# Weight splitting for the next layer during the first FFN's tail: high and low parts, the engines that form them, and where they are queued

A Trainium2 kernel in Tile, reviewed for correctness before it was run.

## The reference

~~~python
import jax, jax.numpy as jnp
from jax import lax
import numpy as np
D_MODEL = 1024
BATCH = 1
SEQ = 512
DEPTH = 2
DEC_BATCH = 1
DEC_SEQ = 64
PAST_LEN = 256
CHUNK = 64
N_EVEN = (DEPTH + 1) // 2
N_ODD = DEPTH // 2
A_HEADS = 8
A_HEAD_DIM = 64
A_WIDTH = A_HEADS * A_HEAD_DIM
Q_BLOCK = 2 * CHUNK
B_WIDTH = D_MODEL // 2
B_BLOCKS = 8
B_BLOCK_DIM = B_WIDTH // B_BLOCKS
RG_CONV = 4
RG_C = 8.0
E_SPLITS = (A_WIDTH, 2 * A_WIDTH, 3 * A_WIDTH, 3 * A_WIDTH + A_HEADS, 3 * A_WIDTH + A_HEADS + B_WIDTH)
E_COLS = 3 * A_WIDTH + A_HEADS + 2 * B_WIDTH
C_WIDTH = D_MODEL
C_GROUPS = 8
C_GROUP_DIM = C_WIDTH // C_GROUPS
C_LEN = 2 * CHUNK
D_FF = 2816
FFN_CONV = 3
ALPHA = (2 * DEPTH) ** 0.25
BETA = (8 * DEPTH) ** -0.25
LN_EPS = 1e-5
kernel_name = 'fox_rglru_gmlp_convffn_stream_step'
def layer_norm(x, g, b):
    xf = x.astype(jnp.float32)
    mu = jnp.mean(xf, axis=-1, keepdims=True)
    var = jnp.mean(jnp.square(xf - mu), axis=-1, keepdims=True)
    return ((xf - mu) * lax.rsqrt(var + LN_EPS) * g + b).astype(x.dtype)
def causal_dwconv(x, state, w, b):
    width = w.shape[0]
    t = x.shape[1]
    xp = jnp.concatenate([state.astype(x.dtype), x], axis=1)
    y = b
    for j in range(width):
        y = y + w[j] * xp[:, j:j + t]
    return y, xp[:, -(width - 1):]
def fox_attend(q, k, v, cq, ck, q_pos, k_pos):
    s = jnp.einsum('bqhd,bkhd->bhqk', q, k).astype(jnp.float32) * (A_HEAD_DIM ** -0.5)
    s = s + (jnp.transpose(cq, (0, 2, 1))[..., :, None] - jnp.transpose(ck, (0, 2, 1))[..., None, :])
    mask = k_pos[None, :] <= q_pos[:, None]
    s = jnp.where(mask, s, -jnp.inf)
    p = jax.nn.softmax(s, axis=-1).astype(v.dtype)
    return jnp.einsum('bhqk,bkhd->bqhd', p, v)
def fox_prompt(q, k, v, c):
    bsz, t, h, d = q.shape
    pos = jnp.arange(t)
    def one_block(i):
        start = i * Q_BLOCK
        qb = lax.dynamic_slice_in_dim(q, start, Q_BLOCK, axis=1)
        cb = lax.dynamic_slice_in_dim(c, start, Q_BLOCK, axis=1)
        return fox_attend(qb, k, v, cb, c, start + jnp.arange(Q_BLOCK), pos)
    out = lax.map(one_block, jnp.arange(t // Q_BLOCK))
    return jnp.transpose(out, (1, 0, 2, 3, 4)).reshape(bsz, t, h, d)
def rg_lru(xb, conv_state, h0, conv_w, conv_b, wa, ba, wx, bx, lam):
    xc, conv_new = causal_dwconv(xb, conv_state, conv_w, conv_b)
    bsz, t, _ = xc.shape
    xg = xc.reshape(bsz, t, B_BLOCKS, B_BLOCK_DIM)
    gate_r = jax.nn.sigmoid(jnp.einsum('btnc,ncd->btnd', xg, wa).reshape(bsz, t, B_WIDTH) + ba)
    gate_i = jax.nn.sigmoid(jnp.einsum('btnc,ncd->btnd', xg, wx).reshape(bsz, t, B_WIDTH) + bx)
    log_a = -RG_C * gate_r.astype(jnp.float32) * jax.nn.softplus(-lam.astype(jnp.float32))
    a = jnp.exp(log_a)
    u = jnp.sqrt(-jnp.expm1(2.0 * log_a)) * (gate_i * xc).astype(jnp.float32)
    u = u.at[:, 0].add(a[:, 0] * h0.astype(jnp.float32))
    def combine(left, right):
        a1, b1 = left
        a2, b2 = right
        return a1 * a2, a2 * b1 + b2
    _, h = lax.associative_scan(combine, (a, u), axis=1)
    return h.astype(xb.dtype), conv_new, h[:, -1].astype(xb.dtype)
def even_mixer(x, past, w_in, b_f, rg_conv_w, rg_conv_b, rg_wa, rg_ba, rg_wx, rg_bx, rg_lam, w_out):
    bsz, t, _ = x.shape
    q, k, v, f, xb, gb = jnp.split(x @ w_in, list(E_SPLITS), axis=-1)
    q = q.reshape(bsz, t, A_HEADS, A_HEAD_DIM)
    k = k.reshape(bsz, t, A_HEADS, A_HEAD_DIM)
    v = v.reshape(bsz, t, A_HEADS, A_HEAD_DIM)
    logf = jax.nn.log_sigmoid((f + b_f).astype(jnp.float32))
    cum = jnp.cumsum(logf, axis=1)
    if past is None:
        attn = fox_prompt(q, k, v, cum)
        conv_s = jnp.zeros((bsz, RG_CONV - 1, B_WIDTH), x.dtype)
        h0 = jnp.zeros((bsz, B_WIDTH), jnp.float32)
    else:
        k_c, v_c, lf_c, conv_s, h0 = past
        plen = k_c.shape[1]
        lf_c = lf_c.astype(jnp.float32)
        rev = jnp.flip(jnp.cumsum(jnp.flip(lf_c, 1), axis=1), 1)
        ck = jnp.concatenate([lf_c - rev, cum], axis=1)
        k_all = jnp.concatenate([k_c.astype(k.dtype), k], axis=1)
        v_all = jnp.concatenate([v_c.astype(v.dtype), v], axis=1)
        attn = fox_attend(q, k_all, v_all, cum, ck, plen + jnp.arange(t), jnp.arange(plen + t))
    h, conv_new, h_last = rg_lru(xb, conv_s, h0, rg_conv_w, rg_conv_b, rg_wa, rg_ba, rg_wx, rg_bx, rg_lam)
    y = jnp.concatenate([attn.reshape(bsz, t, A_WIDTH), jax.nn.gelu(gb) * h], axis=-1) @ w_out
    return y, (k, v, logf, conv_new, h_last)
def odd_mixer(x, w_in, sgu_g, sgu_b, sgu_w, sgu_bias, w_out):
    bsz, t, _ = x.shape
    z = jax.nn.gelu(x @ w_in)
    u, v = jnp.split(z, 2, axis=-1)
    v = layer_norm(v, sgu_g, sgu_b)
    length = min(t, C_LEN)
    nc = t // length
    vg = v.reshape(bsz, nc, length, C_GROUPS, C_GROUP_DIM)
    ws = sgu_w[:, :length, :length] * jnp.tril(jnp.ones((length, length), sgu_w.dtype))
    mixed = jnp.einsum('gts,bnsgc->bntgc', ws, vg) + sgu_bias[:, :length].T[None, None, :, :, None]
    y = (u * mixed.reshape(bsz, t, C_WIDTH)) @ w_out
    return y, v
def conv_ffn(x, conv_state, w_up, conv_w, conv_b, w_down):
    hc, new_state = causal_dwconv(x @ w_up, conv_state, conv_w, conv_b)
    g, u = jnp.split(hc, 2, axis=-1)
    return (jax.nn.gelu(g) * u) @ w_down, new_state
def setup_inputs(seed: int = 0) -> dict:
    key = jax.random.key(seed)
    ks = jax.random.split(key, 40)
    nrm = lambda i, shape: jax.random.normal(ks[i], shape, jnp.float32)
    w_in_e = nrm(10, (N_EVEN, D_MODEL, E_COLS)) * D_MODEL ** -0.5
    w_in_e = w_in_e.at[..., 2 * A_WIDTH:3 * A_WIDTH].multiply(BETA)
    u_a = jax.random.uniform(ks[18], (N_EVEN, B_WIDTH), jnp.float32, minval=0.9, maxval=0.999)
    a_base = u_a ** (1.0 / RG_C)
    return {
        'x_prompt': nrm(0, (BATCH, SEQ, D_MODEL)),
        'x_sample': nrm(1, (DEC_BATCH, DEC_SEQ, D_MODEL)),
        'cache_k': nrm(2, (N_EVEN, DEC_BATCH, PAST_LEN, A_HEADS, A_HEAD_DIM)),
        'cache_v': nrm(3, (N_EVEN, DEC_BATCH, PAST_LEN, A_HEADS, A_HEAD_DIM)) * BETA,
        'cache_logf': jax.nn.log_sigmoid(2.0 + nrm(4, (N_EVEN, DEC_BATCH, PAST_LEN, A_HEADS))),
        'state_rglru_conv': nrm(5, (N_EVEN, DEC_BATCH, RG_CONV - 1, B_WIDTH)),
        'state_rglru_h': nrm(6, (N_EVEN, DEC_BATCH, B_WIDTH)) * 0.5,
        'state_ffn_conv': nrm(7, (DEPTH, DEC_BATCH, FFN_CONV - 1, 2 * D_FF)),
        'w_in_e': w_in_e,
        'b_f': 2.0 + 0.1 * nrm(11, (N_EVEN, A_HEADS)),
        'rg_conv_w': nrm(12, (N_EVEN, RG_CONV, B_WIDTH)) * RG_CONV ** -0.5,
        'rg_conv_b': 0.01 * nrm(13, (N_EVEN, B_WIDTH)),
        'rg_wa': nrm(14, (N_EVEN, B_BLOCKS, B_BLOCK_DIM, B_BLOCK_DIM)) * B_BLOCK_DIM ** -0.5,
        'rg_ba': 0.01 * nrm(15, (N_EVEN, B_WIDTH)),
        'rg_wx': nrm(16, (N_EVEN, B_BLOCKS, B_BLOCK_DIM, B_BLOCK_DIM)) * B_BLOCK_DIM ** -0.5,
        'rg_bx': 0.01 * nrm(17, (N_EVEN, B_WIDTH)),
        'rg_lam': jnp.log(a_base) - jnp.log1p(-a_base),
        'w_out_e': nrm(19, (N_EVEN, A_WIDTH + B_WIDTH, D_MODEL)) * (A_WIDTH + B_WIDTH) ** -0.5 * BETA,
        'w_in_o': nrm(20, (N_ODD, D_MODEL, 2 * C_WIDTH)) * D_MODEL ** -0.5,
        'sgu_g': 1.0 + 0.1 * nrm(21, (N_ODD, C_WIDTH)),
        'sgu_b': 0.01 * nrm(22, (N_ODD, C_WIDTH)),
        'sgu_w': nrm(23, (N_ODD, C_GROUPS, C_LEN, C_LEN)) * C_LEN ** -0.5,
        'sgu_bias': 1.0 + 0.1 * nrm(24, (N_ODD, C_GROUPS, C_LEN)),
        'w_out_o': nrm(25, (N_ODD, C_WIDTH, D_MODEL)) * C_WIDTH ** -0.5 * BETA,
        'ln_mix_g': 1.0 + 0.1 * nrm(26, (DEPTH, D_MODEL)),
        'ln_mix_b': 0.01 * nrm(27, (DEPTH, D_MODEL)),
        'ln_ffn_g': 1.0 + 0.1 * nrm(28, (DEPTH, D_MODEL)),
        'ln_ffn_b': 0.01 * nrm(29, (DEPTH, D_MODEL)),
        'ffn_w_up': nrm(30, (DEPTH, D_MODEL, 2 * D_FF)) * D_MODEL ** -0.5,
        'ffn_conv_w': nrm(31, (DEPTH, FFN_CONV, 2 * D_FF)) * FFN_CONV ** -0.5,
        'ffn_conv_b': 0.01 * nrm(32, (DEPTH, 2 * D_FF)),
        'ffn_w_down': nrm(33, (DEPTH, D_FF, D_MODEL)) * D_FF ** -0.5 * BETA,
    }
def reference(x_prompt, x_sample, cache_k, cache_v, cache_logf, state_rglru_conv, state_rglru_h,
              state_ffn_conv, w_in_e, b_f, rg_conv_w, rg_conv_b, rg_wa, rg_ba, rg_wx, rg_bx, rg_lam,
              w_out_e, w_in_o, sgu_g, sgu_b, sgu_w, sgu_bias, w_out_o, ln_mix_g, ln_mix_b,
              ln_ffn_g, ln_ffn_b, ffn_w_up, ffn_conv_w, ffn_conv_b, ffn_w_down):
    xp, xs = x_prompt, x_sample
    kp_l, vp_l, lfp_l, rcp_l, rhp_l = [], [], [], [], []
    ks_l, vs_l, lfs_l, rcs_l, rhs_l = [], [], [], [], []
    fcp_l, fcs_l, sgv_l = [], [], []
    for layer in range(DEPTH):
        if layer % 2 == 0:
            e = layer // 2
            prm = (w_in_e[e], b_f[e], rg_conv_w[e], rg_conv_b[e], rg_wa[e], rg_ba[e],
                   rg_wx[e], rg_bx[e], rg_lam[e], w_out_e[e])
            mp, (kp, vp, lfp, rcp, rhp) = even_mixer(xp, None, *prm)
            past = (cache_k[e], cache_v[e], cache_logf[e], state_rglru_conv[e], state_rglru_h[e])
            ms, (ks_, vs_, lfs, rcs, rhs) = even_mixer(xs, past, *prm)
            kp_l.append(kp); vp_l.append(vp); lfp_l.append(lfp); rcp_l.append(rcp); rhp_l.append(rhp)
            ks_l.append(ks_); vs_l.append(vs_); lfs_l.append(lfs); rcs_l.append(rcs); rhs_l.append(rhs)
        else:
            o = layer // 2
            prm = (w_in_o[o], sgu_g[o], sgu_b[o], sgu_w[o], sgu_bias[o], w_out_o[o])
            mp, _ = odd_mixer(xp, *prm)
            ms, sv = odd_mixer(xs, *prm)
            sgv_l.append(sv)
        xp = layer_norm(ALPHA * xp + mp, ln_mix_g[layer], ln_mix_b[layer])
        xs = layer_norm(ALPHA * xs + ms, ln_mix_g[layer], ln_mix_b[layer])
        fprm = (ffn_w_up[layer], ffn_conv_w[layer], ffn_conv_b[layer], ffn_w_down[layer])
        zero_fc = jnp.zeros((xp.shape[0], FFN_CONV - 1, 2 * D_FF), xp.dtype)
        fp, fcp = conv_ffn(xp, zero_fc, *fprm)
        fs, fcs = conv_ffn(xs, state_ffn_conv[layer], *fprm)
        fcp_l.append(fcp); fcs_l.append(fcs)
        xp = layer_norm(ALPHA * xp + fp, ln_ffn_g[layer], ln_ffn_b[layer])
        xs = layer_norm(ALPHA * xs + fs, ln_ffn_g[layer], ln_ffn_b[layer])
    return (xp, xs,
            jnp.stack(kp_l), jnp.stack(vp_l), jnp.stack(lfp_l),
            jnp.stack(ks_l), jnp.stack(vs_l), jnp.stack(lfs_l),
            jnp.stack(rcp_l), jnp.stack(rhp_l), jnp.stack(rcs_l), jnp.stack(rhs_l),
            jnp.stack(fcp_l), jnp.stack(fcs_l), jnp.stack(sgv_l))
_drawn_inputs = setup_inputs
def setup_inputs(seed=0):
    import zlib
    import numpy as np
    out = dict(_drawn_inputs(seed))
    spreads = {}
    factors = {'cache_k': 5.435,
     'cache_v': 4.163,
     'cache_logf': 8.0,
     'rg_ba': 22.188,
     'rg_bx': 8.0,
     'sgu_b': 5.705,
     'ln_mix_b': 3.843,
     'ln_ffn_b': 3.846,
     'ffn_conv_b': 8.0}
    for name, (base, spread) in spreads.items():
        noise = np.random.default_rng([zlib.crc32(name.encode()), seed]).standard_normal(out[name].shape)
        drawn = base * np.exp(spread * noise) if base else spread * noise
        out[name] = __import__('jax').numpy.asarray(drawn.astype(out[name].dtype))
    for name, factor in factors.items():
        out[name] = (out[name] * factor).astype(out[name].dtype)
    return out
~~~

## The kernel before

This version passed the check below.

Parts that the change does not touch are left out, as marked.

~~~python
from contextlib import ExitStack
import concourse.bass as bass
import concourse.tile as tile
from concourse import mybir
from concourse._compat import with_exitstack
import concourse._compat as _compat
def _warn_once_fixed(msg, *args, **kwargs):
    kwargs.pop("level", None)
    pass
_compat.warn_once_per_call_stack = _warn_once_fixed
_compat.log.warn_once_per_call_stack = _warn_once_fixed
try:
    import concourse.bass as _b
    _b.log.warn_once_per_call_stack = _warn_once_fixed
except Exception:
    pass
FT = mybir.dt.float32
FR = mybir.dt.float32r
I32 = mybir.dt.int32
AF = mybir.ActivationFunctionType
OP = mybir.AluOpType
D = 1024
TP = 512
TS = 64
T = TP + TS
H2 = T // 2
HALF = ((0, H2), (H2, T))
HALF4 = ((256, T), (0, 256))
DFF = 2816
NJ = DFF // 128
PAST = 256
LEAD = 3
ALPHA = 4 ** 0.25
EPS = 1e-5
NEG = -1e30
CHUNKS = ((0, 2), (2, 5), (5, 8), (8, 11), (11, 14), (14, 17), (17, 22))
RING = 5
EC = 2568
DRAW, ACCUM = 0.75, 2.9
DOWNS = {2: [], 3: [6, 7], 4: [2, 4, 7], 5: [2, 4, 6], 6: [1, 3, 6], 7: [1, 3, 5], 21: []}
# ... lines 41 to 45 left out
class Unit:
    def __init__(self, src, slot, nk, width=128):
        self.src, self.slot, self.nk, self.width = src, slot, nk, width
        self.raw = self.hi = self.lo = None
        self.parts = ((0, nk),)
        self.slots = list(range(nk))
class Pair:
    def __init__(self, one, two, j):
        self.one, self.two, self.j = one, two, j
        self.w = None
class Plan:
    PORT, HOP, LAND = 0.62, 0.03, 2.1
    def __init__(self):
        self.ops, self.wrote, self.read = [], {}, {}
    def add(self, eng, took, fn, reads=(), writes=(), port=False, after=(), tag=""):
        i = len(self.ops)
        deps = set(after)
        for r in reads:
            deps.add(self.wrote.get(r, -1))
        for w in writes:
            deps.add(self.wrote.get(w, -1))
            deps.update(self.read.get(w, ()))
        deps.discard(-1)
        for r in reads:
# ... lines 70 to 74 left out
    def dma(self, eng, took, flight, fn, reads=(), writes=(), after=(), tag=""):
        i = len(self.ops)
        self.add(eng, took, fn, reads, list(writes) + [("issued", i)], after=after, tag=tag)
        self.add("DMA", flight, None, list(reads) + [("issued", i)], [("moved", i)], tag=tag)
        self.add(("landing", i), self.LAND, None, list(reads) + [("moved", i)], writes, tag=tag)
        return i
    def order(self):
        ops, n = self.ops, len(self.ops)
        users = [[] for _ in ops]
        for i, o in enumerate(ops):
# ... lines 85 to 94 left out
        for i, o in enumerate(ops):
            queue.setdefault(o[0], []).append(i)
        left = [len(o[3]) for o in ops]
        at, begin, run, t = [0.0] * n, [None] * n, {}, 0.0
        end = [None] * n
        open_, total = set(queue), 0
        while total < n:
            nxt = 1e18
            for e in list(open_):
# ... lines 104 to 107 left out
                for i in q[:1] if e == "PE" else q[:80]:
                    if left[i] == 0:
                        if at[i] <= t + 1e-9:
                            key = at[i] if e == "DMA" else due[i]
                            if c is None or key < best:
                                c, best = i, key
                        else:
                            nxt = min(nxt, at[i] - t)
                if c is not None:
                    q.remove(c)
                    if not q:
                        open_.discard(e)
                    begin[c] = t
                    run[e] = [c, ops[c][1]]
            both = all(e in run and ops[run[e][0]][4] for e in ("DVE", "POOL"))
            rate = {e: self.PORT if both and e in ("DVE", "POOL") else 1.0 for e in run}
            for e, (i, rem) in run.items():
                nxt = min(nxt, rem / rate[e])
# ... lines 126 to 140 left out
    def emit(self):
        for i in self.order():
            if self.ops[i][2] is not None:
                self.ops[i][2]()
@with_exitstack
def stream_step(ctx, tc, I, O):
    nc = tc.nc
    PE, ACT, DVE, POOL = nc.tensor, nc.scalar, nc.vector, nc.gpsimd
    consts = ctx.enter_context(tc.tile_pool(name="consts", bufs=1))
    raws = ctx.enter_context(tc.tile_pool(name="raws", bufs=4))
    wpool = {"A": ctx.enter_context(tc.tile_pool(name="wA", bufs=4)), "B": None}
    big = ctx.enter_context(tc.tile_pool(name="big", bufs=1))
    drams = ctx.enter_context(tc.tile_pool(name="drams", bufs=1, space=bass.MemoryType.DRAM))
    ctx.enter_context(tc.manual_schedule())
    def opened(name, bufs=1, side=None, space=None):
        es = ExitStack()
        kw = {} if space is None else {"space": space}
        p = es.enter_context(tc.tile_pool(name=name, bufs=bufs, side=side, reuse_waits="tile", **kw))
        return es, p
    x = big.tile([128, 8, T], FT, name="x")
    xh = big.tile([128, 8, T], FR, name="xh")
    xl = big.tile([128, 8, T], FR, name="xl")
    units = []
    steps = []
    def add_plain(u):
        units.append(u)
        steps.append(u)
        return u
    def wsrc(w, off, ncols, c0, k0, nk, slot):
        return Unit(dram(w, off + k0 * 128 * ncols + c0, [[ncols, 128], [128 * ncols, nk], [1, 128]]), slot, nk)
    def wunit(*a):
        return add_plain(wsrc(*a))
    def wpair(one, two, j):
        units.extend((one, two))
        return Pair(one, two, j)
    def vunit(w, ncols, c0, k0, slot, width=512):
        u = Unit(dram(w, k0 * 128 * ncols + c0, [[ncols, 128], [128 * ncols, 2], [1, width]]), slot, 2, width)
        return add_plain(u)
    def weight_list():
        w = I["w_in_e"]
        E = {}
# ... lines 182 to 189 left out
        def ffn_units(layer):
            up, down = {}, {}
            w = I["ffn_w_up"]
            def src(j, s, slot):
                return (w, layer * D * 2 * DFF, 2 * DFF, s * DFF + 128 * j, 0, 8, slot)
            for j in range(2):
                up[j] = [wunit(*src(j, s, "B")) for s in range(2)]
# ... lines 197 to 200 left out
            for c, (j0, j1) in enumerate(CHUNKS):
                for m in range(8):
                    u = down[c, m] = wsrc(I["ffn_w_down"], layer * DFF * D, D, 128 * m, j0, j1 - j0, None)
                    u.slots = [j % RING for j in range(j0, j1)]
                    if c == len(CHUNKS) - 1:
                        units.append(u)
            Fs.append((up, down, tmp))
# ... lines 208 to 214 left out
        for m in range(4, 8):
            Od["u"][m] = wunit(w, 0, 2 * D, 128 * m, 0, 8, "A")
        Od["out"] = [wunit(I["w_out_o"], 0, D, 128 * m, 0, 8, "A") for m in range(8)]
        ffn_units(1)
        return E, Fs, Od
    E, Fs, Od = weight_list()
    st = {"dma": 0, "step": 0, "freed": 0}
    live = {"A": 0, "B": 0}
    def dma_next():
        while st["dma"] < min(len(units), st["freed"] + 4):
            u = units[st["dma"]]
            st["dma"] += 1
            u.raw = raws.tile([128, 1040], FT, name="raw")
            if u.src is not None:
                for k0, k1 in u.parts:
                    nc.sync.dma_start(u.raw[:, k0 * u.width:k1 * u.width].rearrange("p (k c) -> p k c", k=k1 - k0),
                                      u.src[:, k0:k1])
            if st["step"] == 0:
                break
    def free_raw(n):
        st["freed"] += n
        dma_next()
    def wtiles(slot):
        p = wpool[slot]
        cols = 1040 if slot == "A" else 1024
        return p.tile([128, cols], FR, name="whi" + slot), p.tile([128, cols], FR, name="wlo" + slot)
    def step_next():
        if st["step"] >= len(steps):
            return False
        u = steps[st["step"]]
        if u.raw is None or wpool[u.slot] is None or live[u.slot] >= 4:
            return False
        st["step"] += 1
        live[u.slot] += 1
        split(u)
        return True
    def split(u):
        u.hi, u.lo = wtiles(u.slot)
        for i in range(len(u.parts) if u.parts[1:] == () else 1):
            split_part(u, i)
        free_raw(1)
    def split_part(u, i):
        c = slice(u.parts[i][0] * u.width, u.parts[i][1] * u.width)
        ACT.activation(u.hi[:, c], u.raw[:, c], AF.Copy)
        DVE.tensor_sub(u.lo[:, c], u.raw[:, c], u.hi[:, c])
    def pump(n=1):
        for _ in range(n):
            if not step_next():
                break
    def need(us):
        while any(u.hi is None for u in us):
            assert step_next()
    def retire(us):
        for u in us:
            live[u.slot] -= 1
    e0s, e0 = opened("ev0", side="left")
    mones = e0.tile([128, 128], FT, name="mones")
    DVE.memset(mones, 1.0 / D)
    mone = consts.tile([128, 8], FT, name="mone")
    DVE.memset(mone, 1.0 / D)
    jp = e0.tile([128, 384], I32, name="jp")
    POOL.iota(jp, pattern=[[1, 384]], base=0, channel_multiplier=-1)
    ident = consts.tile([128, 128], FT, name="ident")
    DVE.tensor_scalar(ident, jp[:, :128], 0.0, None, op0=OP.is_equal)
    evs, ev = opened("ev", side="right")
    les, lpool = opened("xload", side="right")
    xt = []
    def load_x(t):
        n = 128 if t < 4 else TS
        tl = lpool.tile([128, D], FT, name=f"xt{t}")
        src = dram(I["x_prompt"], t * 128 * D, [[D, 128], [1, D]]) if t < 4 else dram(I["x_sample"], 0, [[D, TS], [1, D]])
        nc.sync.dma_start(tl[:n], src)
        xt.append(tl)
    for u in units[:2]:
        u.parts = ((0, 4), (4, 8))
    load_x(0)
    load_x(1)
    dma_next()
    load_x(2)
    dma_next()
    load_x(3)
    load_x(4)
    dma_next()
    dma_next()
    ones = e0.tile([128, 512], FT, name="ones")
    DVE.memset(ones, 1.0)
    mone4 = consts.tile([128, 8], FR, name="mone4")
    DVE.tensor_scalar(mone4, mone, 4.0, None, op0=OP.mult)
    nmone4 = consts.tile([128, 8], FR, name="nmone4")
    DVE.tensor_scalar(nmone4, mone, -4.0, None, op0=OP.mult)
    nhalf = consts.tile([128, 8], FT, name="nhalf")
    DVE.memset(nhalf, -0.5)
    cmask = ev.tile([128, 128], FT, name="cmask")
# ... lines 308 to 310 left out
    vec = consts.tile([128, 112], FT, name="vec")
    VO = {}
    bf = e0.tile([128, 8], FT, name="bf")
    POOL.dma_start(bf, dram(I["b_f"], 0, [[0, 128], [1, 8]]))
    rows0 = e0.tile([112, 128], FT, name="rows0")
# ... lines 316 to 322 left out
    tri = e0.tile([128, 384], FT, name="tri")
    DVE.tensor_scalar(tri, jp, 128.0, None, op0=OP.is_lt)
    vecF = [consts.tile([128, 264], FT, name=f"vecF{l}") for l in range(2)]
    rowsF = {}
    def load_rowsF(l):
        w, b, s = I["ffn_conv_w"], I["ffn_conv_b"], I["state_ffn_conv"]
        t = [e0.tile([88, 128], FT, name=f"rowsF{l}{i}") for i in range(3)]
# ... lines 330 to 338 left out
    def mmbank():
        name, n = ps["mm"]
        return ps["p"].tile([128, 512], FT, name=name, bufs=n)
    def auxbank():
        return ps["p"].tile([128, 512], FT, name="aux", bufs=2)
    cut = {"h": HALF}
    def triplet(bank, u, k, h, l, half, first, last):
        a, b = cut["h"][half]
        w = u.width
        wh, wl, k = u.hi[:, k * w:(k + 1) * w], u.lo[:, k * w:(k + 1) * w], u.slots[k]
        o = bank[:w, :b - a]
        PE.matmul(o, wh, h[:, k, a:b], start=first, stop=False)
        PE.matmul(o, wh, l[:, k, a:b], start=False, stop=False)
        PE.matmul(o, wl, h[:, k, a:b], start=False, stop=last)
    def sweep(us, half, h, l, post, outer=False, hooks=None, ks=None, extra=None):
        hooks = dict(hooks or {})
        cnt = 0
        ks = ks or list(range(us[0].nk))
        banks = [None] * len(us)
        order = [(i, k) for k in ks for i in range(len(us))] if outer else [(i, k) for i in range(len(us)) for k in ks]
        for i, k in order:
            for c in [c for c in hooks if c <= cnt]:
                hooks.pop(c)()
            if banks[i] is None:
                banks[i] = mmbank()
            triplet(banks[i], us[i], k, h, l, half, k == ks[0], k == ks[-1] and extra is None)
            cnt += 1
            if k == ks[-1]:
                if extra is not None:
                    extra(half, banks[i])
                post(i, half, banks[i])
        for c in sorted(hooks):
            hooks[c]()
    def seq(us, h, l, post, ks=None, hooks=None):
        for i, u in enumerate(us):
            need([u])
            for half in range(2):
                sweep([u], half, h, l, lambda _, hf, b, i=i: post(i, hf, b), ks=ks, hooks=hooks)
                hooks = None
            retire([u])
            pump(2)
    def kouter(us, h, l, post, ks=None, npost=None):
        banks = {}
        npost = len(us) if npost is None else npost
        ks = ks or list(range(us[0].nk))
        for k in ks:
            for i, u in enumerate(us):
                for half in range(2):
                    if (i, half) not in banks:
                        banks[i, half] = mmbank()
                    triplet(banks[i, half], u, k, h, l, half, k == ks[0], k == ks[-1])
                    if k == ks[-1] and i < npost:
                        post(i, half, banks[i, half])
        return banks
    lnp = {}
    class Norm:
        def __init__(self, g, b, first, halves=HALF, nb=96, short=False):
            self.g, self.b, self.first, self.halves, self.nb = g, b, first, halves, nb
            self.s1r, self.cs, self.a1, self.a2, self.st, self.pend = {}, {}, {}, {}, {}, {}
            self.W = max(b - a for a, b in halves)
            self.dve = 7 if halves is HALF else 4
            self.short = short
        def tmp(self, name, half, dt=FT):
            a, b = self.halves[half]
            return lnp["p"].tile([128, self.W], dt, name=f"{name}{half}")[:, :b - a]
        def post(self, m, half, bk):
            a, b = self.halves[half]
            xm, p = x[:, m, a:b], bk[:, :b - a]
            if m < 2 and self.first:
                DVE.scalar_tensor_tensor(xm, xm, ALPHA, p, op0=OP.mult, op1=OP.add)
            else:
# ... lines 410 to 415 left out
        def shift(self):
# ... lines 417 to 422 left out
            for m in (0, 1) if self.short else (2, 3, 0, 1, 4, 5, 6, 7):
                for half in range(2):
                    a, b = self.halves[half]
                    xm = x[:, m, a:b]
                    if m >= 2 and self.first:
                        DVE.scalar_tensor_tensor(xm, xm, ALPHA, self.cs[half], op0=OP.mult, op1=OP.subtract)
                    else:
# ... lines 430 to 439 left out
        def acc(self, m, half):
# ... lines 441 to 447 left out
            sq = lnp["p"].tile([128, self.W], FT, name="sq", bufs=3)[:, :b - a]
# ... lines 449 to 454 left out
            self.pend[half] = (m, sq)
            if m == 7 or (m == 6 and self.halves is not HALF and half):
                self.drain(half)
        def blocks(self, half):
            a, b = self.halves[half]
            return [(j, t, min(self.nb, b - a - t)) for j, t in enumerate(range(0, b - a, self.nb))]
        def stats(self, half):
            v = auxbank()
            bl = self.blocks(half)
            sb = lnp["p"].tile([128, 18], FT, name="sb", bufs=2)
            for q, acc in enumerate((self.a1[half], self.a2[half])):
                for j, t, n in bl:
                    PE.matmul(v[:n, 3 * q + j:3 * q + j + 1], acc[:, t:t + n], mone[:, 0:1], start=True, stop=True)
            n, w = bl[0][2], len(bl)
            if bl[-1][2] < n:
                DVE.memset(sb, 1.0)
# ... lines 471 to 476 left out
            POOL.tensor_tensor(c(3), c(2), nhalf[:n, :w], op=OP.pow)
            self.st[half] = sb
        def spread(self, half, c):
            a, b = self.halves[half]
# ... lines 481 to 484 left out
        def center(self, half):
# ... lines 486 to 489 left out
            for k in range(8):
                if k < 5:
                    DVE.tensor_sub(x[:, k, a:b], x[:, k, a:b], mu)
                else:
                    POOL.tensor_sub(x[:, k, a:b], x[:, k, a:b], ms)
        def scale(self, half, k0, k1):
            a, b = self.halves[half]
            if k0 == 0:
# ... lines 498 to 509 left out
        def low(self, k, half):
            a, b = self.halves[half]
            DVE.tensor_sub(xl[:, k, a:b], x[:, k, a:b], xh[:, k, a:b])
        def hooks(self, half, at=(8, 10, 12, 16)):
            return {at[0]: lambda: self.stats(half), at[1]: lambda: self.center(half),
                    at[2]: lambda: self.scale(half, 0, 4), at[3]: lambda: self.scale(half, 4, 8)}
# ... lines 516 to 552 left out
    NX = 579
    xc = rg.tile([128, 4, NX], FT, name="xc")
    rr = rg.tile([128, 4, NX], FT, name="rr")
    ii = rg.tile([128, 4, NX], FT, name="ii")
    DVE.memset(xbp[:, :, 0:3], 0.0)
    wax = e0.tile([128, 2, 4, 128], FT, name="wax")
# ... lines 559 to 563 left out
    lfc = e0.tile([128, 2, 8], FT, name="lfc")
# ... lines 565 to 599 left out
    def log_sigmoid(z, w, name):
        e, t = e0.tile([128, w], FT, name=name + "e"), e0.tile([128, w], FT, name=name + "t")
        r = ev.tile([128, w], FT, name=name)
# ... lines 603 to 615 left out
    lam = e0.tile([128, 4], FT, name="lam")
    DVE.tensor_copy(lam, vec[:, VO["rg_lam"]:VO["rg_lam"] + 4])
    c8 = ev.tile([128, 4], FT, name="c8")
# ... lines 619 to 626 left out
    cv = ev.tile([128, 2, 512], FT, name="cv")
    ckT = ev.tile([128, 4, PAST], FT, name="ckT")
    ck = e0.tile([128, 2, 512], FT, name="ck")
# ... lines 630 to 632 left out
    gg = ggp.tile([128, 4, T], FT, name="gg")
# ... lines 634 to 644 left out
    NXH = ((0, 290), (290, NX))
# ... lines 646 to 651 left out
    stg = ev.tile([128, 32], FT, name="stg")
# ... lines 653 to 685 left out
    vt = ev.tile([128, 5, 512], FT, name="vt")
# ... lines 687 to 703 left out
    lsz = e0.tile([128, 40], FT, name="lsz")
# ... lines 705 to 741 left out
    nb = e0.tile([8, 832], FT, name="nb")
# ... lines 743 to 751 left out
    nbd = drams.tile([8, 832], FT, name="nbd")
    nc.sync.dma_start(nbd, nb)
    biasb = {}
    def load_bias(p):
        biasb[p] = ev.tile([128, 2, 832], FT, name="biasb", bufs=2)
# ... lines 757 to 762 left out
    def q_tiles(p):
        qh[p] = at.tile([128, TP - 128], FR, name="qh", bufs=3)
        ql[p] = at.tile([128, TP - 128], FR, name="ql", bufs=3)
# ... lines 766 to 797 left out
    stgT = ev.tile([32, 128], FT, name="stgT")
# ... lines 799 to 807 left out
    hh = hp.tile([128, 8, T], FR, name="hh")
    hl = hp.tile([128, 8, T], FR, name="hl")
# ... lines 810 to 838 left out
    def fillers():
# ... lines 840 to 842 left out
        for m in range(2):
            u = E["out"][m]
            need([u])
            obk[m] = [mmbank() if m == 0 else ap_.tile([128, 512], FT, name="s", bufs=2) for _ in range(2)]
# ... lines 847 to 858 left out
    PST, PTT, PVT = {}, {}, {}
# ... lines 860 to 865 left out
    def att_s(p, i):
# ... lines 867 to 870 left out
        pt = at.tile([128, 2, 512], FT, name="pt", bufs=2)
        mx = at.tile([128, 8], FT, name="mx", bufs=3)
        for e in range(2):
            r0 = 64 * e
            bk = ap_.tile([128, 512], FT, name="s", bufs=2)
# ... lines 876 to 897 left out
    def att_t(p, i):
        pt = PST.pop((p, i))
        tt = at.tile([128, 4, 256], FT, name="ptt", bufs=2)
        if i == "s":
            bk = ap_.tile([128, 512], FT, name="t", bufs=2)
# ... lines 903 to 909 left out
        else:
            for c0 in range(0, i + 1, 2):
                n = min(2, i + 1 - c0)
                bk = ap_.tile([128, 512], FT, name="t", bufs=2)
# ... lines 914 to 922 left out
    def att_v(p, i):
        tt = PTT.pop((p, i))
        if i == "s":
            o = ap_.tile([128, 512], FT, name="os", bufs=1)
# ... lines 927 to 936 left out
        if i == 3:
            PVT[p] = ap_.tile([128, 512], FT, name="o", bufs=1)
# ... lines 939 to 947 left out
    def k_out(p):
        kst = at.tile([128, 5, 128], FT, name="kst", bufs=1)
        bk = ap_.tile([128, 512], FT, name="t", bufs=2)
# ... lines 951 to 953 left out
        bk = ap_.tile([128, 512], FT, name="os", bufs=1)
# ... lines 955 to 959 left out
    NI = len(items)
    FILL = {3: (3, 4, 4, 2), 2: (7, 7, 8, 4), 1: (6, 6, 7, 4), 0: (4, 4, 2, 1), "s": (2, 2, 1, 0)}
# ... lines 962 to 1004 left out
    BL = {"B11": (0, 0), "B21": (4, 0), "B22": (4, H2), "t3": (0, H2)}
    def ffn(layer, prev, norm):
        up, down, tmp = Fs[layer]
        V = vecF[layer]
        fes, fp = opened("ffn", side="right")
        hb = [fp.tile([128, 580], FT, name=f"hb{i}") for i in range(4)]
        for t in hb:
            POOL.memset(t[:, 0:2], 0.0)
        stage = fp.tile([128, 4, 44], FT, name="stage")
        sv = V[:, 176:264].rearrange("p (s u) -> p u s", s=2)
        tb, S = {}, {}
        def ytile():
            return fp.tile([128, 578], FT, name="y", bufs=4)
        plan = Plan()
        ys = [ytile() for _ in range(4)]
        draw = fp.tile([128, 384], FT, name="draw")
# ... lines 1021 to 1041 left out
        def load(i):
            u = order_u[i]
            def f():
                u.raw = raws.tile([128, 1040], FT, name="raw")
# ... lines 1046 to 1056 left out
        def pair_weights(g, begun=False):
            j = g.j
            r1, r2 = rres(g.one), rres(g.two)
            R = lambda e, c: (g.one if e == 1 else g.two).raw[:, c]
            W = lambda q: S[j % 2][q]
# ... lines 1062 to 1078 left out
        def split_sums(g, q, r):
            j = g.j
            W = lambda: tuple(t[:, :1024] for t in S[j % 2][q])
            R = lambda: (g.two if q == 2 else g.one).raw[:, :1024]
# ... lines 1083 to 1086 left out
        def split_plain(u, par, q):
            r, w = rres(u), sl(par, q)
            n = u.nk * u.width
            def hi():
                u.hi, u.lo = S[par][q]
                ACT.activation(u.hi[:, :n], u.raw[:, :n], AF.Copy)
# ... lines 1093 to 1138 left out
        def sum_tiles(tp):
            t1b, t2 = tp.tile([128, 2, 2, H2], FR, name="t1b"), tp.tile([128, 2, 4, H2], FR, name="t2")
# ... lines 1141 to 1147 left out
        def x_sums():
            lo, hi = ([x[:, k + 2 * e:k + 2 * e + 2] for e in range(2)] for k in (0, 4))
            L = [[tuple(xr(k + 2 * e + q, h) for q in range(2)) for e in range(2)] for k in (0, 4) for h in range(2)]
            s = [tmp[e].raw[:, :2 * H2].rearrange("p (k c) -> p k c", k=2) for e in range(2)]
            for name in ("t1", "t2", "t4"):
                for e in range(2):
# ... lines 1154 to 1158 left out
                    plan.add("ACT", 0.66, lambda e=e, name=name: ACT.activation(tb[name, 0][e], s[e], AF.Copy), rres(tmp[e]),
                             (th,), tag=name + "hi")
                    plan.add("DVE", 0.76, lambda e=e, name=name: DVE.tensor_sub(tb[name, 1][e], s[e], tb[name, 0][e]),
                             rres(tmp[e]) + (th,), (tl,), True, tag=name + "lo")
            freed(2)
        def x_sum3():
# ... lines 1165 to 1180 left out
        def prod(key, j, q, part, name):
            res = newbank(key)
            h, l = sl(j, q)[part], sl(j, q)[2 + part]
            for k in range(4):
                c = slice(512 * part + 128 * k, 512 * part + 128 * k + 128)
                for n, (w, i) in enumerate(((0, 0), (0, 1), (1, 0))):
                    o, r = operand(name, i, k)
                    mm(key, res, k == 0 and n == 0, k == 3 and n == 2, lambda w=w, c=c: S[j % 2][q][w][:, c],
                       lambda o=o: o, ((h, l)[w], r), tag=f"{key[0]}_{j}")
            return res
        dq = [(c, m) for c in range(len(CHUNKS) - 1) for m in range(8)]
        dn = {"load": 0, "run": 0}
        def d_next():
            i = dn["load"]
            if i >= len(dq):
                return
            dn["load"] += 1
            u = down[dq[i]]
            n = u.nk * 128
            h, l = sl(i, 1)[1], sl(i, 1)[3]
            def hi():
                u.hi, u.lo = (t[:, 512:512 + n] for t in S[i % 2][1])
                ACT.activation(u.hi, draw[:, :n], AF.Copy)
            plan.dma("SP", 0.4, DRAW, lambda: nc.sync.dma_start(
                draw[:, :n].rearrange("p (k c) -> p k c", k=u.nk), u.src), (), ("draw",), tag=f"draw{i}")
            plan.add("ACT", 0.15 + n * 0.00094, hi, ("draw",), (h,), tag=f"dhi{i}")
            plan.add("DVE", 0.14 + n * 0.0011, lambda: DVE.tensor_sub(u.lo, draw[:, :n], u.hi), ("draw", h), (l,), True,
                     tag=f"dlo{i}")
        def d_unit():
# ... lines 1210 to 1214 left out
            for half in range(2):
                a, b = HALF[half]
                key = ("D", i, half)
                br = newbank(key, True)
                for k in range(u.nk):
                    hs = [("hidden", u.slots[k], q) for q in "hl"]
                    for n, (w, q) in enumerate(((0, 0), (0, 1), (1, 0))):
                        mm(key, br, k == 0 and n == 0, k == u.nk - 1 and n == 2,
                           lambda w=w, k=k: (u.hi, u.lo)[w][:, 128 * k:128 * k + 128],
                           lambda q=q, k=k, a=a, b=b: (hh, hl)[q][:, u.slots[k], a:b], (res[w], hs[q]), aux=True, tag=f"D{i}.{half}")
                def z(c=c, m=m, a=a, b=b, key=key):
# ... lines 1226 to 1232 left out
        def window(g, nxt, prev_j, downs):
# ... lines 1234 to 1240 left out
            def before_down():
                c = dq[dn["run"]][0]
                if rest and CHUNKS[c][1] > prev_j:
                    rest.pop()()
            B = lambda n: bank[n, j][:, :H2]
# ... lines 1246 to 1277 left out
        def plain_second(i):
            br = [newbank(("G", 2 * i + q)) for q in range(2)]
            for k in range(8):
                for q in range(2):
# ... lines 1282 to 1285 left out
                    for e, (a, b) in enumerate(((0, 0), (0, 1), (1, 0))):
                        mm(key, r, k == 0 and e == 0, k == 7 and e == 2, lambda u=u, a=a, c=c: (u.hi, u.lo)[a][:, c],
                           lambda b=b, k=k: (xh, xl)[b][:, k, H2:], (w[2 * a + k // 4], ("B12", b, k // 2) if k < 4 else ("B", b)),
                           tag=f"G{2 * i + q}")
# ... lines 1290 to 1301 left out
        need(us)
        S[1] = [(u.hi, u.lo) for u in us]
        S[0] = [wtiles("A") for _ in range(4)]
        live["A"] += 4
        g2 = up[2]
        hooks = prev.hooks(1, (13, 15, 17, 20))
        def begin():
            (h1, l1), (h2, l2) = S[0][0], S[0][1]
            ACT.activation(h2[:, a_], g2.two.raw[:, b_], AF.Copy)
            ACT.activation(h1[:, :1024], g2.one.raw[:, :1024], AF.Copy)
            DVE.tensor_sub(l2[:, a_], g2.two.raw[:, b_], h2[:, a_])
            DVE.tensor_sub(l1[:, :1024], g2.one.raw[:, :1024], h1[:, :1024])
        hooks[2] = begin
        sweep(us, 0, xh, xl, g_first, outer=True, hooks=hooks)
        retire(us)
        close_ln()
        tes, tp = opened("tsum", side="right")
        sum_tiles(tp)
        loaded["dma"], loaded["freed"] = st["dma"], st["freed"]
        x_sums()
        pair_weights(g2, begun=True)
# ... lines 1323 to 1325 left out
        tail_of(0)
        last = len(CHUNKS) - 1
        dl = [down[last, m] for m in range(8)]
        plain_second(1)
        base(1, 1)
        x_sum3()
        for j in range(2, NJ):
            window(up[j], up.get(j + 1), j - 1, DOWNS[j])
        assert dn["run"] == len(dq)
        for m in range(8):
            split_plain(dl[m], m // 4, m % 4)
        tail_of(NJ - 1)
        cut["h"] = norm.halves
        kb = {(m, half): newbank(("K", m, half)) for m in range(3) for half in range(2)}
        for k in range(dl[0].nk):
            for m in range(3):
                for half, (a, b) in enumerate(norm.halves):
                    s = dl[0].slots[k]
                    w = sl(0, m)
                    for n, (e, q) in enumerate(((0, 0), (0, 1), (1, 0))):
                        mm(("K", m, half), kb[m, half], k == 0 and n == 0, k == dl[0].nk - 1 and n == 2 and m < 2,
                           lambda m=m, e=e, k=k: (dl[m].hi, dl[m].lo)[e][:, 128 * k:128 * k + 128],
                           lambda q=q, s=s, a=a, b=b: (hh, hl)[q][:, s, a:b], (w[2 * e + k // 4], ("hidden", s, "hl"[q])), w=b - a,
                           took=0.0065 + (b - a) * 0.000439, tag=f"K{m}.{half}")
        plan.emit()
        st["dma"], st["freed"] = loaded["dma"], loaded["freed"]
        tes.close()
        banks = {k: bank["K", k[0], k[1]] for k in kb}
        bk = auxbank()
        sT = ytile()[:88, :256].rearrange("p (q c) -> p q c", q=2)
        for q in range(2):
            PE.transpose(bk[:88, 128 * q:128 * q + 128],
                         stage[:, 2 * q:2 * q + 2, :].rearrange("p a u -> p (a u)"), ident)
        ACT.activation(sT, bk[:88, :256].rearrange("p (q c) -> p q c", q=2), AF.Copy)
        for q in range(2):
            nc.sync.dma_start(dram(O[12 + q], layer * 4 * DFF, [[128, 88], [1, 128]]), sT[:, q])
        fes.close()
        open_ln()
        for i in range(2):
            for half in range(2):
                norm.post(i, half, banks[i, half])
        live["A"] -= 3
        def shift():
            norm.shift()
            for half in range(2):
                norm.unshift(half, banks[2, half])
                norm.post(2, half, banks[2, half])
        return dl[3:8], {2: shift}
    def ffn_tail(rest, norm):
        us, hooks = rest
        hooks.update({c: pump for c in (5, 9, 13)})
        post = lambda i, hf, b: norm.post(3 + i, hf, b)
        sweep(us, 0, hh, hl, post, hooks=hooks, extra=norm.unshift)
        hooks = norm.hooks(0, (7, 9, 11, 15))
        sweep(us[0:1], 1, hh, hl, post, extra=norm.unshift)
        live["A"] -= 1
        pump(1)
        sweep(us[1:], 1, hh, hl, lambda i, hf, b: post(i + 1, hf, b), hooks={c - 5: f for c, f in hooks.items()},
              extra=norm.unshift)
    n2 = Norm(("ln_ffn_g", 0), ("ln_ffn_b", 0), False, short=True)
    ffn_tail(ffn(0, n1, n2), n2)
    wes["es"].close()
    wpool["B"] = None
    oes, op = opened("odd", side="right")
    def u_post(m, half, bk):
        a, b = HALF[half]
        ACT.activation(x[:, m, a:b], bk[:, :H2], AF.Gelu_apprx_tanh)
    first_group([Od["u"][m] for m in range(4)], u_post, n2)
    vo = op.tile([128, 5, D], FT, name="vo")
    gB = op.tile([128, D], FT, name="gB")
    bB = op.tile([128, D], FT, name="bB")
    sB = op.tile([128, 8, 128], FT, name="sB")
    wsr = op.tile([128, 8, 128], FT, name="wsr")
    wsT = op.tile([128, 8, 128], FT, name="wsT")
    nc.sync.dma_start(wsr, dram(I["sgu_w"], 0, [[128, 128], [128 * 128, 8], [1, 128]]))
    nc.sync.dma_start(gB, dram(I["sgu_g"], 0, [[0, 128], [1, D]]))
    nc.sync.dma_start(bB, dram(I["sgu_b"], 0, [[0, 128], [1, D]]))
    nc.sync.dma_start(sB, dram(I["sgu_bias"], 0, [[0, 128], [128, 8], [1, 128]]))
    up_mask = op.tile([128, 128], FT, name="up_mask")
    jo = op.tile([128, 128], I32, name="jo")
    POOL.iota(jo, pattern=[[1, 128]], base=0, channel_multiplier=-1)
    DVE.tensor_scalar(up_mask, jo, 0.0, None, op0=OP.is_ge)
    def vo_post(sw):
        def f(t, n, bk):
            ACT.activation(vo[:n, t, 512 * sw:512 * sw + 512], bk[:n], AF.Gelu_apprx_tanh)
        return f
    v_sweep(Od["v"][0], vo_post(0))
    for g0 in (0, 4):
        bk = auxbank()
        for g in range(4):
            PE.transpose(bk[:, 128 * g:128 * g + 128], wsr[:, g0 + g], ident)
        DVE.tensor_mul(wsT[:, g0:g0 + 4], bk.rearrange("p (g t) -> p g t", g=4),
                       up_mask[:, None, :].to_broadcast([128, 4, 128]))
    bst = op.tile([128, 5, 2, 6], FT, name="bst")
    mv = op.tile([128, 5, 2], FT, name="mv")
    DVE.memset(mv, 1.0)
    rsv = op.tile([128, 5], FT, name="rsv")
# ... lines 1423 to 1433 left out
    for t in range(5):
        n = 128 if t < 4 else TS
        ACT.activation(vo[:n, t], vo[:n, t], AF.Identity, scale=rsv[:n, t:t + 1], bias=mv[:n, t, 0:1])
        DVE.tensor_mul(vo[:n, t], vo[:n, t], gB[:n])
        (POOL if t < 3 else DVE).tensor_add(vo[:n, t], vo[:n, t], bB[:n])
    nc.sync.dma_start(dram(O[14], 0, [[D, TS], [1, D]]), vo[:TS, 4])
    ms = op.tile([128, 8, TS], FT, name="ms")
# ... lines 1441 to 1445 left out
    def mix(g):
# ... lines 1447 to 1449 left out
        mt = op.tile([128, T], FT, name="mt", bufs=3)
# ... lines 1451 to 1474 left out
    retire([Od["u"][7]])
    pump(2)
    n3 = Norm(("ln_mix_g", 8), ("ln_mix_b", 8), True)
    us = Od["out"][0:2]
# ... lines 1479 to 1493 left out
    retire(us)
    pump(2)
    tail_units(Od["out"][2:8], n3)
    n4 = Norm(None, None, False, HALF4, 128, short=True)
    dl, last_hooks = ffn(1, n3, n4)
    fes, fp = opened("fin", side="right")
    gB2 = fp.tile([128, D], FT, name="gB2")
    bB2 = fp.tile([128, D], FT, name="bB2")
    nc.sync.dma_start(gB2, dram(I["ln_ffn_g"], D, [[0, 128], [1, D]]))
    nc.sync.dma_start(bB2, dram(I["ln_ffn_b"], D, [[0, 128], [1, D]]))
    FB = ((256, 128), (384, 128), (512, 64), (0, 128), (128, 128))
# ... lines 1505 to 1510 left out
    def fin_early(blk):
        yts[blk] = (fp.tile([128, D], FT, name="yt", bufs=3) if blk < 3 else raws.tile([128, 1040], FT, name="raw")[:, :D])
# ... lines 1513 to 1520 left out
    def fin_parts(blk):
        half, j = (0, blk) if blk < 3 else (1, blk - 3)
        n = FB[blk][1]
        sb = n4.st[half]
        return yts[blk][:n, :512], yts[blk][:n, 512:], sb[:n, j:j + 1], sb[:n, 9 + j:10 + j], sb[:n, 12 + j:13 + j], n
    def fin_shift(half):
        sb = n4.st[half]
        w = len(n4.blocks(half))
        DVE.tensor_scalar(sb[:, 15:15 + w], sb[:, 0:w], -1.0, None, op0=OP.mult)
        POOL.tensor_mul(sb[:, 12:12 + w], sb[:, 15:15 + w], sb[:, 9:9 + w])
    def fin_q0(blk, late):
        y0, _, mu, rs, nm, n = fin_parts(blk)
        if not late:
            DVE.scalar_tensor_tensor(y0, y0, mu, gB2[:n, :512], op0=OP.subtract, op1=OP.mult)
        else:
            DVE.scalar_tensor_tensor(y0, y0, rs, bB2[:n, :512], op0=OP.mult, op1=OP.add)
            fin_out(blk, 0)
    def fin_norm(blk, bk):
        _, y1, mu, rs, nm, n = fin_parts(blk)
        ACT.activation(y1, bk, AF.Identity, scale=rs, bias=nm)
    def fin_q1(blk, e0, e1):
        _, y1, mu, rs, nm, n = fin_parts(blk)
# ... lines 1543 to 1553 left out
    post = lambda i, hf, b: n4.post(3 + i, hf, b)
    hooks = {12 + 5 * q: (lambda q=q: fin_early(q)) for q in range(3)}
    hooks.update(last_hooks)
    sweep(dl, 0, hh, hl, post, hooks=hooks, extra=n4.unshift)
    sweep(dl, 1, hh, hl, post, extra=n4.unshift,
          hooks={4: stats_a, 6: lambda: fin_early(3), 8: lambda: fin_a(0), 11: lambda: fin_early(4),
                 13: lambda: fin_a(1), 18: lambda: fin_a(2)})
    qb = {}
# ... lines 1562 to 1583 left out
_INS = ['x_prompt', 'x_sample', 'cache_k', 'cache_v', 'cache_logf', 'state_rglru_conv', 'state_rglru_h',
# ... lines 1585 to 1587 left out
_OUTS = [(1, 512, 1024), (1, 64, 1024), (1, 1, 512, 8, 64), (1, 1, 512, 8, 64), (1, 1, 512, 8),
         (1, 1, 64, 8, 64), (1, 1, 64, 8, 64), (1, 1, 64, 8), (1, 1, 3, 512), (1, 1, 512), (1, 1, 3, 512),
         (1, 1, 512), (2, 1, 2, 5632), (2, 1, 2, 5632), (1, 1, 64, 1024)]
def kernel(**inputs):
# ... lines 1592 to 1598 left out
    for name in _INS:
        a = _np.ascontiguousarray(inputs[name])
        arrays[f"in_{name}_dram"] = a
        I[name] = nc.dram_tensor(f"in_{name}_dram", a.shape, _mybir.dt.from_np(a.dtype), kind="ExternalInput").ap()
    for i, shape in enumerate(_OUTS):
        O.append(nc.dram_tensor(f"out_{i}_dram", shape, _mybir.dt.float32, kind="ExternalOutput").ap())
# ... lines 1605 to 1609 left out
~~~

## The change

While the last down-projection units of layer 0 run, the kernel prepares the first three weight units of the odd mixer. The change takes that work off the Vector engine. ACT writes the rounded high part and its negative, and an accumulating DMA on the GpSimd queue adds the raw weights to the negative, leaving `raw - hi` in the low tile. The three hooks move to counts 1, 7 and 12 so that the DMA latency stays hidden behind the sweep.

~~~diff
--- before.py
+++ after.py
@@ -256,8 +256,19 @@
     def split_part(u, i):
         c = slice(u.parts[i][0] * u.width, u.parts[i][1] * u.width)
         ACT.activation(u.hi[:, c], u.raw[:, c], AF.Copy)
         DVE.tensor_sub(u.lo[:, c], u.raw[:, c], u.hi[:, c])
+    def pump_late():
+        if st["step"] < len(steps) and steps[st["step"]].raw is not None and live["A"] < 4:
+            u = steps[st["step"]]
+            st["step"] += 1
+            live[u.slot] += 1
+            u.hi, u.lo = wtiles(u.slot)
+            n = u.nk * u.width
+            ACT.activation(u.hi[:, :n], u.raw[:, :n], AF.Copy)
+            ACT.activation(u.lo[:, :n], u.raw[:, :n], AF.Copy, scale=-1.0)
+            POOL.dma_start(u.lo[:, :n], u.raw[:, :n], accum_op=OP.add)
+            free_raw(1)
     def pump(n=1):
         for _ in range(n):
             if not step_next():
                 break
@@ -1372,9 +1383,9 @@
                 norm.post(2, half, banks[2, half])
         return dl[3:8], {2: shift}
     def ffn_tail(rest, norm):
         us, hooks = rest
-        hooks.update({c: pump for c in (5, 9, 13)})
+        hooks.update({c: pump_late for c in (1, 7, 12)})
         post = lambda i, hf, b: norm.post(3 + i, hf, b)
         sweep(us, 0, hh, hl, post, hooks=hooks, extra=norm.unshift)
         hooks = norm.hooks(0, (7, 9, 11, 15))
         sweep(us[0:1], 1, hh, hl, post, extra=norm.unshift)
~~~

## The check

The check is the build for the chip, then a run in the instruction-level simulator with its race detector on. The run must end, and the outputs must be finite and agree with the reference within bounds. The ways it can end:

A. it passes
B. a data race: two accesses to the same memory (SBUF, PSUM or DRAM) that nothing orders, a PSUM bank conflict among them
C. a semaphore race: a wait that different increments can meet, or an increment or clear that is not ordered with a wait and can change what the wait sees
D. deadlock or hang: instructions wait on each other for ever, whether the build finds the cycle, the simulator stops, or the run times out
E. NaN or inf turns up in an output or on the way
F. wrong values: finite, but they differ from the reference by more than the check allows
G. a read of memory that was never written or still holds another tile's data, or an access out of bounds
H. the build refuses the kernel: no space, an operand or instruction that the hardware rules do not allow, or a check of the builder such as low-precision accumulation
I. the chip stops the program with an error

## The review, before the run

**Low tile, numerics and dtype (highest risk).** `ACT.activation(u.lo[:, :n], u.raw[:, :n], AF.Copy, scale=-1.0)` writes float32r. Round-to-nearest is symmetric in sign, so the tile holds exactly `-hi`. `POOL.dma_start(u.lo[:, :n], u.raw[:, :n], accum_op=OP.add)` then adds float32 raw into a float32r destination.

The Trainium skill's "DMA: Bandwidth & Descriptors" counts a float32r destination as a cast. It allows both cast and accumulate on the GpSimd path only, and the transfer is on that path.

If the sum is formed in fp32 and rounded at the store, `raw - hi` is the same residual that `DVE.tensor_sub` produced. If the source were rounded to float32r before the add, the result would be 0. The first three `Od["u"]` units would then lose their `wl` product. No line of the kernel settles this order. Nor does any line shown prove that the builder accepts cast and accumulate together for float32r.

**Order on `u.lo`.** ACT writes it, the DMA reads and rewrites it, and PE reads it in `triplet`. The DMA names `u.lo` as its output, so Tile makes it wait for ACT and makes the matmuls wait for its full completion. Each element is named once, so no additions collide inside the transfer.

**Order on `u.raw`.** ACT reads it twice and the DMA once, all emitted before `free_raw(1)`. The next `raw` tile on that slot is loaded by `nc.sync.dma_start`, which waits for every accessor, the GpSimd DMA included. `raws` has 4 slots, and `dma_next` stays within `freed + 4`. Safe.

**Slot counts in pool A.** `ffn` sets `live["A"] += 4` for `S[0]`. `dl[0..3]` sit in `S[0]` through `split_plain(dl[m], m // 4, m % 4)`. `live["A"] -= 3` leaves 1, for `dl[3]`.

The three hooks raise it to 4, and each passes `live["A"] < 4`. The new tiles take the slots of `dl[0]`, `dl[1]` and `dl[2]`. All matmuls on those units were emitted in `plan.emit()`, before the sweep starts. Running at count 1 instead of 5 is therefore still after the last reader in program order. `shift` at count 2 needs only banks and `norm` data, not `dl[2].hi`.

After `live["A"] -= 1`, `pump(1)` takes the fourth unit the old way.

**Hooks.** The sweep has 5 units of 5 k-steps (chunk 17 to 22), so 25 counts. Hooks 1, 2, 7 and 12 all fire, and none share a key. A unit whose raw is missing is skipped by that hook.

**Slot type.** The guard tests `live["A"]` and not `live[u.slot]`. The steps due here are the odd mixer's units; the visible ones are slot "A", and `wpool["B"]` is set to None straight afterwards. Safe for this single call site, since layer 1 does not use `ffn_tail`.

**Deadlock.** The GpSimd DMA waits for ACT, ACT waits for earlier PE reads and the raw load, and SP waits for the GpSimd DMA. Under `manual_schedule` every such edge points backwards in emission order, so there is no cycle.

**Uninitialised reads and bounds.** `n = u.nk * u.width` is 1024 for these units, against tiles 1040 wide. The same range of `raw`, `hi` and `lo` is written before it is read.

**PSUM.** No bank, accumulation group or evacuation changes.

**`scale` on Copy.** The skill's "ScalarE: Activation LUTs" gives `func(scale * in + bias)` and says that multiplying by a constant runs on this engine. The sign is therefore applied.

**Least trust.** The accumulating DMA from float32 into float32r deserves the least trust: first whether the build accepts it, then the point at which it rounds. Ordering and slot counts are closed by the lines above. The remaining doubt is one of operand rules and rounding.

A 0.56, B 0.04, C 0.01, D 0.03, E 0.01, F 0.12, G 0.02, H 0.20, I 0.01.

Forecast: A.

## The result

The version passed the check. It also gave the right result on a Trainium2 chip.

## Which parts matter

Each of these was run through the same check:

- the change without its part at lines 1376 to 1376 (from `hooks.update({c: pump for c in (5, 9, 13)})`) of the kernel before: passed the check

## Why

**What the pass shows.** The version passed, and it gave the right result on a Trainium2 chip. The run without line 1376 also passed, but it says nothing about the new path. With `hooks.update({c: pump for c in (5, 9, 13)})` kept, nothing in the diff calls `pump_late`, so that run matches the kernel before.

**The low tile.** ACT writes `hi = round(raw)` and then `lo = round(-raw)` with `scale=-1.0`. If that rounding treats both signs alike, as rounding to nearest does, `lo` starts as `-hi`. The transfer with `accum_op=OP.add` adds `raw`, which, if the sum is rounded only at the store, leaves `raw - hi`, the value `DVE.tensor_sub` formed before. Without `scale=-1.0`, `lo` would be about twice `raw`, `hi + lo` about three times it, and the three units' products grossly wrong (not run).

**Order on `u.lo`.** The Trainium skill's "DMA: Bandwidth & Descriptors" says an accumulate reads its destination and writes it later, with nothing holding the bytes in between; the cure is to wait for completion. Here the earlier writer is ACT, the accumulate is one transfer per tile, and the readers are the `wl` matmuls of `triplet`. `u.lo` is named as the operand in all three, so the tracked dependences put ACT first, then the full transfer, then PE. A negation issued after the accumulate would overwrite the sum (not run).

**Order on `u.raw`.** Two ACT reads and the transfer's read all precede `free_raw(1)` in the code. The load that reuses the slot waits for every accessor of the old tile, the transfer included. Moving `free_raw(1)` above the transfer would put the reload ahead of it in the code only: Tile would still make the reload wait for every accessor of the old tile (not run).

**Slots of pool A.** `live["A"] += 4` covers `S[0]`. `split_plain(dl[m], m // 4, m % 4)` places `dl[0]` to `dl[3]` there, and `live["A"] -= 3` leaves 1. Three hooks can raise it to 4, each behind `live["A"] < 4`. The matmuls of `dl[0]` to `dl[2]` were emitted by `plan.emit()`, before the hook at count 1, so the reused slots wait only on earlier instructions. A fifth tile would have needed the slot of `dl[3]`, which is still read in `sweep(us[0:1], 1, ...)` (not run).

**Hook counts.** The sweep has 5 units of 5 k-steps, 25 counts. The keys 1, 7 and 12 do not collide with `shift` at 2.

**What stays open.** `pump_late` does nothing when the next unit's `raw` is None, and the loading lines inside `ffn` are left out. But with a raw missing at a hook, nothing would load it before the `need` of `first_group`, whose `assert step_next()` would stop the build, so the three hooks took the new path. So the build accepts this float32-to-float32r accumulate. The place of the rounding is not settled. If the source were rounded first, the low tiles of `pump_late` would be 0, and the bounds of the check are not printed, so the pass alone does not exclude that.

## On a chip

The version was run on a Trainium2 chip and gave the right result, so the usual gap between simulator and chip is closed for that run. Whether the chip rounds the accumulated float32r value at the same point as the simulator is shown by nothing printed, since only a right result is reported.

## The review in hindsight

The forecast was right. The deciding step was to close ordering and slots by counting: `live["A"]` from 4 to 1 and then up to 4, with the matmuls of `dl[0]` to `dl[2]` emitted "in `plan.emit()`, before the sweep starts". That left only the operand rules and the rounding of the accumulate, which it named as the place of least trust and kept at 0.20 for H and 0.12 for F.

One real gap remains. It noted that "A unit whose raw is missing is skipped", yet did not draw the consequence: nothing would load it before `need`, whose `assert step_next()` would then stop the build. `step_next` returns False when `u.raw is None`, and `free_raw`, which loads the next raw, runs only after a split, so the pass shows that the guard `steps[st["step"]].raw is not None` held at the hooks.

## What to carry to other kernels

When a subtract becomes a negated copy plus an accumulating DMA, check three things: one transfer per destination with a completion wait on both sides, source tiles reused only after the transfer has completed, and the sign of the copy with the rounding of both the copy and the accumulate. Check also which path allows the transfer: cast and accumulate during DMA are both tied to the GpSimd queue. When a run with one part left out turns the new function into dead code, its pass says nothing about that function.
